# A change to a kernel

A Trainium2 kernel in raw Bass. Each change is traced through the code before it is run; then its result is given, and at the end why.

## The inputs

From the reference program:

~~~python
D_MODEL = 1024
BATCH = 1
SEQ = 512
DEPTH = 2
LRU_WIDTH = D_MODEL
LRU_BLOCKS = 8
LRU_BLOCK = LRU_WIDTH // LRU_BLOCKS
CONV_WIDTH = 4
LRU_C = 8.0
FOX_HEADS = 16
FOX_HEAD_DIM = D_MODEL // FOX_HEADS
FOX_WIDTH = FOX_HEADS * FOX_HEAD_DIM
FOX_BLOCK = 128
MLSTM_HEADS = 8
MLSTM_HEAD_DIM = D_MODEL // MLSTM_HEADS
MLSTM_WIDTH = MLSTM_HEADS * MLSTM_HEAD_DIM
MLSTM_CHUNK = 64
N_BRANCHES = 3
PEER_HEADS = 8
PEER_TOPK = 16
N_KEYS = 128
N_EXPERTS = N_KEYS * N_KEYS
PEER_QDIM = 256
PEER_HALF = PEER_QDIM // 2
PEER_BLOCK = 64
NORM_EPS = 1e-6
IN_SIZES = (LRU_WIDTH, 3 * FOX_WIDTH, FOX_HEADS, 3 * MLSTM_WIDTH, 2 * MLSTM_HEADS, MLSTM_WIDTH, N_BRANCHES * D_MODEL)
IN_COLS = LRU_WIDTH + 3 * FOX_WIDTH + FOX_HEADS + 3 * MLSTM_WIDTH + 2 * MLSTM_HEADS + MLSTM_WIDTH + N_BRANCHES * D_MODEL
kernel_name = 'hybrid_rglru_fox_mlstm_peer'
~~~

The reference program's inputs, by name, type and shape:

~~~text
x: float32 [1, 512, 1024]
norm1_w: float32 [2, 1024]
w_in: float32 [2, 1024, 11296]
lru_conv_w: float32 [2, 4, 1024]
lru_conv_b: float32 [2, 1024]
lru_wa: float32 [2, 8, 128, 128]
lru_ba: float32 [2, 1024]
lru_wx: float32 [2, 8, 128, 128]
lru_bx: float32 [2, 1024]
lru_lambda: float32 [2, 1024]
fox_fgate_b: float32 [2, 16]
mlstm_igate_b: float32 [2, 8]
mlstm_fgate_b: float32 [2, 8]
mlstm_norm_w: float32 [2, 1024]
merge_gate_b: float32 [2, 3072]
w_br_lru: float32 [2, 1024, 1024]
w_br_fox: float32 [2, 1024, 1024]
w_br_mlstm: float32 [2, 1024, 1024]
w_out: float32 [2, 1024, 1024]
norm2_w: float32 [2, 1024]
peer_wq: float32 [2, 1024, 2048]
peer_subkeys1: float32 [2, 128, 128]
peer_subkeys2: float32 [2, 128, 128]
peer_u: float32 [2, 16384, 1024]
peer_v: float32 [2, 16384, 1024]
final_norm_w: float32 [1024]
~~~

## The kernel

This version passes the check below. Parts that the changes do not touch are left out, as marked.

~~~python
from contextlib import ExitStack
from itertools import chain
import concourse.bass as bass
from concourse import mybir
import numpy as np
F32 = mybir.dt.float32
F32R = mybir.dt.float32r
I32 = mybir.dt.int32
U32 = mybir.dt.uint32
ALU = mybir.AluOpType
ACT = mybir.ActivationFunctionType
AX = mybir.AxisListType
ds = bass.ds
P = 128
SEQ = 512
D = 1024
DEPTH = 2
TT = SEQ // P
KC = D // P
EPS = 1e-6
FOX_H, FOX_D = 16, 64
ML_H, ML_D = 8, 128
CONV = 4
TOPK = 16
N_KEYS = 128
# ... lines 26 to 28 left out
C_LRU, C_FOX, C_FOXF = 0, D, D + 3 * D
C_ML = C_FOXF + FOX_H
C_MLI = C_ML + 3 * D
C_MLF = C_MLI + ML_H
C_O = C_MLF + ML_H
C_GATE = C_O + D
NROW = ML_H + FOX_H
I_ROW = 32
GATES = I_ROW + ML_H
DENSE = 3
# ... lines 39 to 45 stand in the diff
NG = 6
ROUNDS = dict(LRU=2, FV=2, MA=4, FQ=4, MV=2, MB=4, MO=2, MQ=4, MC=4, OUT=2, WQ=4, UE=NCHUNK // 4, VE=NCHUNK // 4)
NROUND = sum(ROUNDS.values())
ROUND0 = {p: sum(list(ROUNDS.values())[:n]) for n, p in enumerate(ROUNDS)}
NSTREAM = 4 * ROUND0["UE"]
LOADS = {p: n for p, n in ROUNDS.items() if p not in ("WQ", "UE")}
NLOAD = sum(LOADS.values())
LOAD0 = {p: sum(list(LOADS.values())[:n]) for n, p in enumerate(LOADS)}
DRAINS = {p: n for p, n in ROUNDS.items() if p != "VE"} | dict(ACC=1)
NDRAIN = sum(DRAINS.values())
# ... lines 56 to 62 stand in the diff
_at = 0
for _n, _w in (("conv_w", CONV * KC), ("conv_b", KC), ("ba", KC), ("bx", KC), ("gate_b", 3 * KC),
               ("lam", KC), ("nw", KC), ("fbias", 1), ("ibias", 1), ("sub", 2 * P), ("wgate", KC * GATES)):
# ... lines 66 to 69 left out
class Count:
    def __init__(self, sem, plan, credit=0):
        self.sem, self.plan, self.credit, self.start = sem, plan, credit, {}
        n = 0
        for phase, (iters, per) in plan.items():
            self.start[phase] = n
            n += iters * per
        self.total = n
    def at(self, L, phase, i, n):
        return L * self.total + i * self.plan[phase][1] + (self.start[phase] + n + self.credit)
class Chain:
    def __init__(self, eng, count, L, phase, i):
        self.eng, self.count, self.where, self.n = eng, count, (L, phase, i), 0
    def step(self, ins):
        ins.then_inc(self.count.sem, 1)
# ... lines 85 to 104 left out
def build(nc, x_in, w_stream, w_lru, pvec, nrows, fnorm, u_tab, v_tab, out):
    g_spill = nc.dram_tensor("g_spill", (NCHUNK // 4, P, 4 * ND), F32).ap()
    w_spill = nc.dram_tensor("w_spill", (NB, P, NCHUNK * WB), F32).ap()
    with ExitStack() as ctx:
        def sb(name, shape, dt=F32):
            return ctx.enter_context(nc.sbuf_tensor(name, shape, dt))
        def sem(name):
            return ctx.enter_context(nc.semaphore(name))
        bank = [ctx.enter_context(nc.psum_tensor(f"bank{b}", [P, SEQ], F32)) for b in range(2)]
# ... lines 114 to 116 left out
        vg_at = -(-nc.sbuf_base // 32) * 32
        vg = sb("vg", [P, 2 * KC, SEQ])
        hn_at = nc.sbuf_base
        hn = sb("hn", [P, TT, D])
        big_at = nc.sbuf_base
        big = sb("big", [P, 2 * KC, SEQ])
        att_at = nc.sbuf_base
# ... lines 124 to 129 stand in the diff
        y_lo = nc.alloc_sbuf_tensor_at("y_lo", [P, KC, SEQ], F32R, offset=big_at)
        m_hi = nc.alloc_sbuf_tensor_at("m_hi", [P, KC, SEQ], F32R, offset=vg_at)
        m_lo = nc.alloc_sbuf_tensor_at("m_lo", [P, KC, SEQ], F32R, offset=big_at + 4 * KC * SEQ)
        xT = sb("xT", [P, KC, SEQ], F32R)
        w_hi = [sb(f"w_hi{b}", [P, D], F32R) for b in range(2)]
        w_lo = [sb(f"w_lo{b}", [P, D], F32R) for b in range(2)]
        ring = [sb(f"ring{s}", [P, D]) for s in range(4)]
        pv = sb("pv", [P, PV_KEPT])
        nwb = sb("nwb", [P, D])
# ... lines 139 to 143 left out
        qk = sb("qk", [P, 4, SEQ])
# ... lines 145 to 151 left out
        iota_f = sb("iota_f", [P, TOPK])
# ... lines 153 to 158 left out
        iota_k = sb("iota_k", [P, N_KEYS])
# ... lines 160 to 172 left out
        vst = sb("vst", [P, TT, 2, P])
# ... lines 174 to 180 left out
        R = merged[:, 4:8, :]
        TI = og[:, 0:4, :]
        A = og[:, 4:8, :]
# ... lines 184 to 199 left out
        kval = bflat[:, 2048:2304].rearrange("p (g n) -> p g n", g=16)
        vals = bflat[:, 2304:3328].rearrange("p (t a n) -> p t a n", t=TT, n=TOPK)
        idxf = bflat[:, 3328:4352].rearrange("p (t a n) -> p t a n", t=TT, n=TOPK)
# ... lines 203 to 208 stand in the diff
        eqb = att[:, 1024:2048]
        tv = att[:, 2048:2176].rearrange("p (h n) -> p h n", h=PEER_H)
        posa = att[:, 2176:2304]
# ... lines 212 to 214 left out
        wts_s = att[:, 2816:2944]
# ... lines 216 to 219 left out
        posu = att[:, 3336:3464].bitcast(U32)
        posu2 = att[:, 3464:3720].bitcast(U32).rearrange("p (a n) -> p a n", a=2)
        vflat = vg[:, :, :].rearrange("p a n -> p (a n)")
# ... lines 223 to 232 stand in the diff
        cf = [att[:, n * ND:(n + 1) * ND] for n in range(2)]
        ch = [nc.alloc_sbuf_tensor_at(f"ch{n}", [P, ND], F32R, offset=att_at + 4 * (1024 + n * ND)) for n in range(2)]
        cl = [nc.alloc_sbuf_tensor_at(f"cl{n}", [P, ND], F32R, offset=big_at + 4 * (4 * ND + n * ND)) for n in range(2)]
        def pcol(name, a, b=None):
            c0 = PV_COLS[name][0]
            return pv[:, c0 + a:c0 + (a + 1 if b is None else b)]
# ... lines 239 to 250 left out
        proj_done = sem("proj_done")
        g_ready = [sem(f"g_ready{q}") for q in range(NG)]
        g_stored = [sem(f"g_stored{s}") for s in range(4)]
        g_loaded = [sem(f"g_loaded{z}") for z in range(2)]
# ... lines 255 to 261 stand in the diff
        pad_ready = sem("pad_ready")
        ms_final = sem("ms_final")
        sd_final = sem("sd_final")
# ... lines 265 to 267 left out
        work = [dict(N1=(1, 2), G=(1, int(b == 0)), LRU=(2, 2), COLS=(1, int(b >= 2)),
                     FQ=(4, (8, 8, 16, 22)[b]), MQ=(4, (4, 4, 6, 6)[b]), N2=(1, 2), WQ=(4, 1),
                     UT=(DENSE, int(b == 2)), UW=(WROUNDS, 2 * int(b < 2)), ACC=(1, 1))
                for b in range(4)]
        drained += [Count(drained_sem[4 + b], {p: n for p, n in work[b].items() if p != "UT"}, 1) for b in range(4)]
        filled = {4 + b: Count(sem(f"filled{4 + b}"), {p: n for p, n in work[b].items() if p != "ACC"}) for b in range(4)}
        one = lambda *names: {n: (1, 1) for n in names}
        layer_done = Count(sem("layer_done"), one("L"), 1)
        ms_ready = Count(sem("ms_ready"), one("N1", "N2"))
        sd_ready = Count(sem("sd_ready"), one("N1", "N2"))
        xh_ready = Count(sem("xh_ready"), dict(N1=(1, KC), N2=(1, KC)))
        split = dict(G=(1, 1), **{p: (n, 4) for p, n in ROUNDS.items() if p != "VE"})
        vsplit = dict(VE=(ROUNDS["VE"], 4))
        hi_done = Count(sem("hi_done"), split)
        split_ready = Count(sem("split_ready"), split)
        turned = Count(sem("turned"), dict(UE=(ROUNDS["UE"], 4)))
        vhi_done = Count(sem("vhi_done"), vsplit)
# ... lines 285 to 291 stand in the diff
        conv_done = Count(sem("conv_done"), dict(LRU=(2, 4)))
        la_ready = Count(sem("la_ready"), dict(LRU=(2, 1)))
        ea_ready = Count(sem("ea_ready"), dict(LRU=(2, 2)))
# ... lines 295 to 313 left out
        best_done = Count(sem("best_done"), dict(WQ=(4, 1)), 1)
        wsm_in = Count(sem("wsm_in"), dict(T=(TT, 1)))
# ... lines 316 to 321 stand in the diff
        cf_ready = Count(sem("cf_ready"), vsplit)
        ch_ready = Count(sem("ch_ready"), vsplit)
        cl_ready = Count(sem("cl_ready"), vsplit)
        dve_step = Count(sem("dve_step"), dict(
            N1=(1, 1), P=(1, 17), G=(1, 23), LRU=(2, 21), FQ=(4, 16), MQ=(4, 6),
            N2=(1, 5), WQ=(3, 82)))
        last_key_step = Count(sem("last_key_step"), dict(REST=(1, 88)))
        square_done = Count(sem("square_done"), dict(T=(TT, 1)), TT)
        choose_step = Count(sem("choose_step"), dict(T=(DENSE, 64)))
        sparse_step = Count(sem("sparse_step"), dict(S=(1, 68)))
        dve_total = dve_step.total
        def stand(eng):
            eng.sem_inc(waits_taken, 1)
# ... lines 335 to 340 left out
        def slots_done(L, phase, i, n):
            return 4 * rnd(L, phase, i) + (n + 4)
        block = ctx.enter_context(nc.Block())
        @block.sync
        def _(sp):
            sp.dma_start(x[:, :, :], x_in.rearrange("(t p) d -> p t d", p=P)).then_inc(x_loaded, 16)
            def load_round(L, r, src):
                for s in range(4):
                    sp.wait_ge(proj_done, 4 * (L * NROUND + r) + (s + 1))
                    sp.dma_start(ring[s][:, :], src(s)).then_inc(w_ready[s], 16)
            def query_round(L, i):
                for s in range(4):
                    sp.wait_ge(proj_done, slots_done(L, "WQ", i, s - 3))
                    src = w_stream[L * NSTREAM + (4 * i + (4 * ROUND0["WQ"] + s))].rearrange("(k b) n -> b k n", b=32)
                    for q in range(4):
                        sp.dma_start(ring[s][32 * q:32 * q + 32, :].rearrange("b (k n) -> b k n", k=4),
                                     src[:, :, 256 * q:256 * q + 256]).then_inc(wq_ready[s], 16)
# ... lines 358 to 368 stand in the diff
            def load_value(L, i, s):
                sp.dma_start(ring[s][:, :], v_tab[ds(L * N_KEYS * N_KEYS + 4 * P * i + s * P, P), :])\
                    .then_inc(w_ready[s], 16)
            def store_gelu(L, i, s):
                sp.wait_ge(drained_sem[s], drnd(L, "UE", i) + 2)
                sp.dma_start(g_spill[ds(i, 1), :, s * ND:(s + 1) * ND].rearrange("o p n -> (o p) n"), gst[s])\
                    .then_inc(g_stored[s], 16)
            def load_gelu(L, i, z):
                sp.dma_start(gin[z], g_spill[ds(i, 1), :, :].rearrange("o p (s n) -> (o p) s n", s=4))\
                    .then_inc(g_loaded[z], 16)
            def load_weights(i, q):
                sp.dma_start(win[q].rearrange("p b i t -> p b (i t)"),
                             w_spill[:, :, ds(4 * WB * i, 4 * WB)].rearrange("b p n -> p b n")).then_inc(w_loaded[q], 16)
            with sp.Fori(0, DEPTH) as L:
                with sp.Fori(0, ROUND0["WQ"]) as r:
                    load_round(L, r, lambda s: w_stream[L * NSTREAM + (4 * r + s)])
                with sp.Fori(0, ROUNDS["WQ"]) as i:
                    query_round(L, i)
# ... lines 387 to 395 stand in the diff
                    for z in range(2):
                        expert_round(L, 4 * b + (LEAD + 1 + 2 * z))
                        expert_round(L, 4 * b + (LEAD + 2 + 2 * z))
                        for w in range(2):
                            sp.wait_ge(drained_sem[4 + w], drained[4 + w].at(L, "UW", 4 * b, 4 * z + 4))
                            stand(sp)
                        sp.dma_start(w_spill[ds(2 * b + z, 1), :, :].rearrange("o p n -> (o p) n"), wst_at[z])\
                            .then_inc(w_stored[z], 16)
                for i in range(LEAD + 1 + WROUNDS, ROUNDS["UE"]):
                    expert_round(L, i)
                for z in range(2):
                    sp.wait_ge(w_stored[z], 16 * (NB // 2) * (L + 1) + 16)
                load_weights(0, 0)
                for s in range(4):
                    sp.wait_ge(g_stored[s], 16 * ROUNDS["UE"] * (L + 1))
                load_gelu(L, 0, 0)
                load_gelu(L, 1, 1)
# ... lines 413 to 419 stand in the diff
                    load_value(L, 0, s)
                for s in range(4):
                    store_gelu(L, ROUNDS["UE"] - 1, s)
                for s in range(4):
                    sp.wait_ge(proj_done, slots_done(L, "VE", 1, s - 3))
                    load_value(L, 1, s)
                for s in range(4):
                    sp.wait_ge(g_stored[s], 16 * ROUNDS["UE"] * (L + 1) + 16)
                stand(sp)
                def value_round(i, y, weights=True):
                    sp.wait_ge(cf_ready.sem, cf_ready.at(L, "VE", i, -4))
# ... lines 431 to 433 left out
                    for s in range(4):
                        sp.wait_ge(proj_done, slots_done(L, "VE", i, s - 3))
# ... lines 436 to 441 left out
            sp.wait_ge(layer_done.sem, DEPTH + 1)
            sp.dma_start(nwb[:, :], fnorm.partition_broadcast(P)).then_inc(fnw_loaded, 16)
            for t in range(TT):
                sp.wait_ge(out_ready, t + 1)
                sp.dma_start(out[t * P:(t + 1) * P, :], hn[:, t, :]).then_inc(out_done, 16)
            sp.wait_ge(out_done, 16 * TT)
        @block.gpsimd
        def _(pool):
# ... lines 450 to 454 left out
            nc.gpsimd.iota(iota_i[:, :], pattern=[[1, TOPK]], base=0, channel_multiplier=0).then_inc(pool_step, 1)
            nc.gpsimd.iota(iota_ki[:, :], pattern=[[1, N_KEYS]], base=0, channel_multiplier=0).then_inc(pool_step, 1)
# ... lines 457 to 463 left out
            nc.gpsimd.tensor_copy(iota_f[:, :], iota_i[:, :]).then_inc(consts_ready, 1)
            nc.gpsimd.tensor_copy(iota_k[:, :], iota_ki[:, :]).then_inc(consts_ready, 1)
# ... lines 466 to 470 left out
            def gather(L, table, n):
                if n >= NG:
                    pool.wait_ge(g_used.sem, g_used.at(L, "U", 0, n - NG + 1))
                stand(pool)
                nc.gpsimd.indirect_dma_start(
                    out=grow[n % NG], out_offset=None, in_=table,
                    in_offset=bass.IndirectOffsetOnAxis(ap=eidx[:, n % SLOTS:n % SLOTS + 1], axis=0))\
                    .then_inc(g_ready[n % NG], 16)
            def expert_low(L, r, s):
                pool.wait_ge(hi_done.sem, hi_done.at(L, "UE", r, s + 1))
# ... lines 481 to 493 left out
            def split_round(L, ph, i, slots=range(4)):
                for s in slots:
                    if ph == "WQ":
                        pool.wait_ge(wq_ready[s], 64 * (ROUNDS["WQ"] * L + i) + 64)
                    else:
                        pool.wait_ge(w_ready[s], loaded(L, ph, i))
                    pool.wait_ge(proj_done, slots_done(L, ph, i, s - 1))
# ... lines 501 to 504 left out
            with pool.Fori(0, DEPTH) as L:
# ... lines 506 to 512 left out
                with pool.Fori(0, 4) as i:
# ... lines 514 to 516 left out
                    nc.gpsimd.tensor_copy(sel[0:NROW, :, :], ident[0:NROW, ds(4 * i + ML_H, 4)]
                                          .unsqueeze(2).to_broadcast([NROW, 4, P])).then_inc(sel_ready.sem, 1)
# ... lines 519 to 522 left out
                with pool.Fori(0, 4) as i:
# ... lines 524 to 526 left out
                    stand(pool)
                    nc.gpsimd.tensor_copy(sel[:, 0:2, :], head_hot[:, ds(2 * i, 2)]
                                          .unsqueeze(2).to_broadcast([M_AT + ML_H, 2, P])).then_inc(sel_ready.sem, 1)
                    for s in range(4):
                        pool.wait_ge(drained[s].sem, drained[s].at(L, "MV", 1, 1))
                    stand(pool)
                    nc.gpsimd.tensor_copy(vst[:, :, :, :].rearrange("p t a n -> p t (a n)"),
                                          v_sb[:, :, ds(2 * P * i, 2 * P)]).then_inc(vst_ready.sem, 1)
                    split_round(L, "MQ", i, (2, 3))
                split_rounds(L, "MC")
                split_rounds(L, "OUT")
                split_rounds(L, "WQ")
                with pool.Fori(0, LEAD + 4) as r:
                    for c in range(4):
                        expert_low(L, r, c)
                pool.wait_ge(eidx_ready.sem, eidx_ready.at(L, "T", 0, 2))
                for n in range(NG):
                    gather(L, u_tab, n)
                n, used = NG, 0
                for c in range(4 * (LEAD + 4), 2 * NCHUNK):
                    if c < NCHUNK:
                        expert_low(L, c // 4, c % 4)
                    elif c % 2 == 0:
                        value_low(L, c // 4 - ROUNDS["UE"], c % 4)
                    for _ in range(used):
                        if n < 2 * SLOTS:
                            gather(L, u_tab if n < SLOTS else v_tab, n)
                            n += 1
                    used = ROWS[c]
                assert n == 2 * SLOTS
        @block.tensor
        def _(pe):
# ... lines 559 to 563 left out
            def transpose_norm(L, ph):
                for c in range(KC):
                    b = 4 + c % 4
                    fill_wait(b, L, ph, 0, c // 4)
                    for t in range(TT):
                        if c == 0:
                            pe.wait_ge(hn_ready.sem, hn_ready.at(L, ph, 0, t + 1))
# ... lines 571 to 589 left out
            def project(L, ph, i, s, x, low_wait=lambda: None):
                pe.wait_ge(split_ready.sem, split_ready.at(L, ph, i, s + 1))
                pe.wait_ge(drained_sem[s], drnd(L, ph, i) + 1)
                high_low(bank[s][:, :], lambda c: [w[s % 2][:, c * P:(c + 1) * P] for w in (w_hi, w_lo)], x, low_wait)\
                    .then_inc(proj_done, 1)
            def project_tokens(L, ph, i, hi, lo):
                for s in range(4):
# ... lines 597 to 608 left out
                    mm.then_inc(proj_done, 1)
# ... lines 610 to 620 left out
            with pe.Fori(0, DEPTH) as L:
# ... lines 622 to 624 left out
                high_low(bank[4][0:GATES, :], lambda c: [w[0][:, c * GATES:(c + 1) * GATES] for w in (w_hi, w_lo)],
                         x_parts(xl_mix), lambda: low_wait(L, "N1")).then_inc(filled[4].sem, 1)
# ... lines 627 to 782 left out
                    pe.wait_ge(hi_done.sem, hi_done.at(L, "UE", i, s + 1))
                    pe.wait_ge(drained_sem[(s + 2) % 4], drnd(L, "UE", i) + 1 + s // 2)
# ... lines 785 to 789 left out
                    pe.wait_ge(split_ready.sem, split_ready.at(L, "UE", i, s + 1))
# ... lines 791 to 795 left out
                    pe.wait_ge(drained_sem[s], drnd(L, "UE", 0) + 1)
# ... lines 797 to 801 left out
                    pe.wait_ge(chosen.sem, chosen.at(L, "T", d, 1))
# ... lines 803 to 805 left out
                        pe.wait_ge(hot_ready.sem, hot_ready.at(L, "UW", 8 * d, 0))
# ... lines 807 to 814 left out
                            pe.wait_ge(hot_ready.sem, hot_ready.at(L, "UW", k + 8 * d, s + 1))
# ... lines 816 to 849 left out
                last = ROUNDS["VE"] - 1
# ... lines 851 to 859 left out
        def _(act):
# ... lines 861 to 890 left out
            with act.Fori(0, DEPTH) as L:
                act.wait_ge(layer_done.sem, layer_done.at(L, "L", 0, 0))
# ... lines 893 to 898 left out
                act.wait_ge(hn_ready.sem, hn_ready.at(L, "N1", 0, TT))
# ... lines 900 to 902 left out
                    tile = lp[:, 0, :] if ph == "P" else rows[:, 1, :]
# ... lines 904 to 938 left out
                with act.Fori(0, 4) as i:
                    for s in range(4):
                        proj_wait(L, "FQ", i, s)
                        nc.scalar.activation(qk[:, s, :], bank[s][:, :], ACT.Copy,
                                             scale=FOX_D ** -0.5 if s % 2 == 0 else 1.0)\
# ... lines 944 to 946 left out
                    for kind, u in fox_steps():
# ... lines 948 to 965 left out
                        if kind == "Y":
                            act.wait_ge(filled[7].sem, filled[7].at(L, "FQ", i, n7 + 1))
                            nc.scalar.copy(yT[:, 2 * i + u, :], bank[7][:, :]).then_inc(drained_sem[7], 1)
# ... lines 969 to 988 left out
                with act.Fori(0, 4) as i:
# ... lines 990 to 992 left out
                    for s in range(4):
                        proj_wait(L, "MQ", i, s)
                        nc.scalar.activation(qk[:, s, :], bank[s][:, :], ACT.Copy,
                                             scale=ML_D ** -0.5 if s % 2 == 1 else 1.0)\
                            .then_inc(drained_sem[s], 1)
                        if s in (1, 2):
# ... lines 999 to 1002 left out
                            nc.scalar.copy(gb, bank[6][:, :]).then_inc(drained_sem[6], 1)
# ... lines 1004 to 1009 left out
                            for k in range(TT):
                                gs = gcol[:, k, ds(2 * i + p, 1)]
                                if k < TT - 1:
                                    nc.scalar.activation(E[:, p, k, P:SEQ - k * P], gb[:, (k + 1) * P:], ACT.Exp,
                                                         scale=-1.0, bias=gs)
                                nc.scalar.activation(E[:, p, k, 0:P], gdm[:, k, :], ACT.Exp, scale=-1.0, bias=gs)\
                                    .then_inc(dec_ready.sem, 1)
                    for p in range(2):
                        act.wait_ge(filled[6].sem, filled[6].at(L, "MQ", i, 3 + 2 * p))
                        nc.scalar.copy(hh[:, p, :], bank[6][:, :]).then_inc(drained_sem[6], 1)
# ... lines 1020 to 1031 left out
                    nc.scalar.copy(y_hi[:, ds(2 * i, 2), :], yT[:, ds(2 * i, 2), :]).then_inc(y_hi_ready.sem, 1)
                merge_gates(L, "MC", 2)
                evac_norm(L, "N2")
                with act.Fori(0, 4) as i:
                    for s in range(4):
                        proj_wait(L, "WQ", i, s)
                        nc.scalar.copy(qk[:, s, :], bank[s][:, :]).then_inc(drained_sem[s], 1)
# ... lines 1039 to 1044 left out
                def soft(t, w):
                    act.wait_ge(wsm_in.sem, wsm_in.at(L, "T", t, 1))
                    nc.scalar.activation(w, w, ACT.Exp).then_inc(wsm_out.sem, 1)
                def expert_high(i, s):
                    act.wait_ge(turned.sem, turned.at(L, "UE", i, s + 1))
                    act.wait_ge(proj_done, slots_done(L, "UE", i, s - 1))
                    nc.scalar.copy(w_hi[s % 2][:, :], ring[2 + s % 2][:, :]).then_inc(hi_done.sem, 1)
                def value_high(i, s):
                    act.wait_ge(w_ready[s], loaded(L, "VE", i))
                    act.wait_ge(proj_done, slots_done(L, "VE", i, s - 1))
                    nc.scalar.copy(w_hi[s % 2][:, :], ring[s][:, :]).then_inc(vhi_done.sem, 1)
                def gelu_of(i, s):
                    act.wait_ge(proj_done, slots_done(L, "UE", i, s + 1))
                    act.wait_ge(g_stored[s], 16 * (L * ROUNDS["UE"] + i) + 16)
                    nc.scalar.activation(gst[s], bank[s % 2][:, 0:ND], ACT.Gelu_apprx_tanh).then_inc(drained_sem[s], 1)
                def weights_out(k, s):
                    b, z, at = 4 + s % 2, k // 2 % 2, 16 * (k % 2) + 4 * s
                    if at == 0:
                        act.wait_ge(w_stored[z], 4 * (L * WROUNDS + k // 4 * 4) + 16)
# ... lines 1064 to 1071 stand in the diff
                            value_high(0, s - 2)
# ... lines 1073 to 1079 stand in the diff
                    expert_high(0, s)
                with act.Fori(0, LEAD - 1) as i:
                    round_of(i)
                soft(0, wts)
                round_of(LEAD - 1, tile=0)
                for d in range(DENSE):
                    for y in range(8):
                        if y == 7 and d == 0:
# ... lines 1088 to 1095 stand in the diff
                def coef_high(i, s):
                    act.wait_ge(cf_ready.sem, cf_ready.at(L, "VE", i, s + 1))
                    act.wait_ge(proj_done, slots_done(L, "VE", i, s - 1))
                    nc.scalar.copy(ch[s % 2][:, :], cf[s % 2]).then_inc(ch_ready.sem, 1)
# ... lines 1100 to 1106 left out
                act.wait_ge(g_used.sem, g_used.at(L, "V", 0, 0))
# ... lines 1108 to 1113 left out
        def _(dve):
            V = nc.vector
            dve.sem_inc(proj_done, 4)
# ... lines 1117 to 1135 left out
            def norm(L, ph, a):
                c = Chain(dve, dve_step, L, ph, 0)
                if a == 0:
                    dve.wait_ge(square_done.sem, square_done.at(L, "T", 0, 0))
# ... lines 1140 to 1148 left out
                for t in range(TT):
                    if a == 0:
                        ins = scale_rows(t, nwb[:, :])
                    else:
                        for q in range(4):
                            ins = scale_block(t, q)
                    ins.then_inc(hn_ready.sem, 1)
# ... lines 1156 to 1179 left out
            def merge(L, ph):
                with dve.Fori(0, 4) as i:
                    for j in range(2):
                        dve.wait_ge(proj_done, slots_done(L, ph, i, 3 + j))
# ... lines 1184 to 1201 left out
            with dve.Fori(0, DEPTH) as L:
# ... lines 1203 to 1211 left out
                dve.wait_ge(zexp_out.sem, zexp_out.at(L, "P", 0, 1))
# ... lines 1213 to 1254 left out
                with dve.Fori(0, 2) as i:
                    c = Chain(dve, dve_step, L, "LRU", i)
                    for k in range(CONV):
                        for s in range(4):
# ... lines 1259 to 1261 left out
                            src = xpad[:, ds(4 * i + s, 1), k:k + SEQ]
# ... lines 1263 to 1265 left out
                            else:
                                ins = V.scalar_tensor_tensor(out=xc[:, s, :], in0=src, scalar=w, in1=xc[:, s, :],
# ... lines 1268 to 1274 left out
                    for s in range(4):
                        b = 4 + 2 * (s % 2)
                        dve.wait_ge(drained_sem[b], drained[b].at(L, "LRU", i, s // 2 + 1))
                        ins = V.tensor_scalar(R[:, s, :], R[:, s, :], 1.0, dcol(nsp, 4 * i + s), ALU.add, ALU.mult)
# ... lines 1279 to 1294 left out
                    for s in range(4):
                        ins = V.tensor_tensor_scan(yT[:, 4 * i + s, :], A[:, s, :], TI[:, s, :], 0.0, ALU.mult, ALU.add)
# ... lines 1297 to 1400 left out
                with dve.Fori(0, 2) as i:
                    dve.wait_ge(proj_done, slots_done(L, "OUT", i, 4))
# ... lines 1403 to 1420 left out
                def best_keys(c, i, t0, t1):
                    yield from top16(c, keys, kval, kidx, [TT * s + t for s in range(4) for t in range(t0, t1)])
                    for dst, src in ((vals, kval), (idxf, kidx)):
                        by_tile = src.rearrange("p (s t) n -> p t s n", t=TT)
                        c.step(V.tensor_copy(dst[:, t0:t1, ds(4 * i, 4), :],
                                             by_tile[:, t0:t1, :, :]))
                    c.wait()
                    stand(dve)
                    yield
                LAST = ROUNDS["WQ"] - 1
# ... lines 1431 to 1442 left out
                last_keys = Chain(dve, last_key_step, L, "REST", 0)
                full = [P, HH, TOPK, TOPK]
                small = [P, PEER_H, TOPK]
                def choose(t, w):
# ... lines 1447 to 1450 left out
                    for part in range(2):
# ... lines 1452 to 1468 left out
                        if part == 0 and t:
                            last = 0 if sparse else t - 1
                            dve.wait_ge(filled[6].sem, filled[6].at(L, "UT", last, 1))
# ... lines 1472 to 1478 stand in the diff
                            c.step(V.tensor_tensor(eq4, eq4, i4[:, hs, half, :].unsqueeze(2).to_broadcast(full), ALU.mult))
                            c.wait()
# ... lines 1481 to 1484 left out
                        if sparse:
                            c.step(V.tensor_scalar(e2[:, ks], e2[:, ks], first_expert[:, :], None, ALU.add))
                            c.wait()
                            V.scalar_tensor_tensor(out=eidx[:, ks], in0=e1[:, ks], scalar=float(N_KEYS), in1=e2[:, ks],
                                                   op0=ALU.mult, op1=ALU.add).then_inc(eidx_ready.sem, 1)
                        yield
                    w3 = w.rearrange("p (h n) -> p h n", h=PEER_H)
                    V.tensor_tensor(w3, tv, tv[:, :, 0:1].to_broadcast(small), ALU.subtract).then_inc(wsm_in.sem, 1)
                    yield
                    dve.wait_ge(wsm_out.sem, wsm_out.at(L, "T", (0, 2, 3, 1)[t], 1))
# ... lines 1495 to 1498 left out
                    ins = V.tensor_tensor(w3, w3, ssum.unsqueeze(2).to_broadcast(small), ALU.mult)
                    if sparse:
                        c.step(ins)
                        c.wait()
                        dve.wait_ge(gact_ready.sem, gact_ready.at(L, "V", 0, 1))
                        c.step(V.tensor_tensor(coef, gact, wts_s, ALU.mult))
                        c.wait()
                    else:
                        ins.then_inc(chosen.sem, 1)
                    c.close()
                    yield
                KEYS_PIECES = 6
                PIECES = 2 * 14 + 2
                BEFORE_SOFT = PIECES - 1
                def advance(pieces, count):
# ... lines 1514 to 1530 stand in the diff
                    advance(first, pieces[n - 2])
                    turn(n)
                def one_hots(k, s):
                    b, at = s % 2, 16 * (k % 8) + 4 * s
# ... lines 1535 to 1553 stand in the diff
                def add_row(n):
                    dve.wait_ge(g_ready[(SLOTS + n) % NG], landed(SLOTS + n))
                    dve.wait_ge(g_used.sem, g_used.at(L, "V", 0, n))
                    V.scalar_tensor_tensor(out=pair[:, :], in0=grow[(SLOTS + n) % NG], scalar=coef[:, n:n + 1],
                                           in1=pair[:, :] if n else x[:, SP_T, :], op0=ALU.mult, op1=ALU.add)\
                        .then_inc(g_used.sem, 1)
                used = 0
                sparse_choice = choose(SP_T, wts_s)
                upto = KEYS_PIECES + BEFORE_SOFT
                pieces = [shares(upto, 16), [0] * 16 + shares(upto, 14) + [0, 1], [0] * 32 + shares(upto, 30) + [0, 1]]
                choices = [chain(best_keys(last_keys, LAST, SP_T, SP_T + 1), sparse_choice),
                           chain(best_keys(last_keys, LAST, 1, 2), choose(1, wts)),
                           chain(best_keys(last_keys, LAST, 2, 3), choose(2, wts))]
                for n in range(4 * LEAD, NCHUNK):
                    turn(n)
                    j = n - 4 * LEAD
                    if j < 4 * WROUNDS:
                        one_hots(j // 4, j % 4)
                    for choice, steps in zip(choices, pieces):
                        advance(choice, sum(steps[j:j + 1]))
                    for _ in range(ROWS[n]):
                        dot(used)
                        used += 1
# ... lines 1577 to 1579 left out
                def coefs(i, s):
                    q = i % 4
                    dve.wait_ge(g_loaded[i % 2], 16 * (L * (ROUNDS["VE"] // 2) + i // 2 + 1))
                    dve.wait_ge(w_loaded[q], 16 * (L * (ROUNDS["VE"] // 4) + i // 4 + 1))
# ... lines 1584 to 1588 left out
                def coefs_low(i, s):
                    dve.wait_ge(ch_ready.sem, ch_ready.at(L, "VE", i, s + 1))
                    dve.wait_ge(proj_done, slots_done(L, "VE", i, s - 1))
# ... lines 1592 to 1597 left out
                used = 0
# ... lines 1599 to 1613 left out
                dve.wait_ge(proj_done, slots_done(L, "VE", ROUNDS["VE"] - 1, 4))
# ... lines 1615 to 1617 left out
                dve.wait_ge(g_used.sem, g_used.at(L, "V", 0, SLOTS))
                V.tensor_copy(x[:, SP_T, :], pair[:, :]).then_inc(drained_sem[2], 1)
                dve.wait_ge(drained_sem[2], drnd(L, "ACC", 0) + 2)
                dve.sem_inc(drained_sem[3], 1)
                square_sum(SP_T).then_inc(square_done.sem, 1)
# ... lines 1623 to 1683 left out
    for L in range(DEPTH):
# ... lines 1685 to 1695 left out
        both = np.stack([np.asarray(lru_wa[L]), np.asarray(lru_wx[L])], axis=1)
# ... lines 1697 to 1713 left out
~~~

## The check

Each version is built for the chip and then run in the instruction-level simulator with its race detector on. The run must end, and the outputs must be finite and agree with the reference within bounds. A version can fail by a data race, a semaphore race, a deadlock, NaN or inf, wrong values, a read of memory that it has not written, or a refusal by the build. The simulator fills memory that was never written with NaN and refuses most reads of bytes that still belong to an earlier tile. The race detector takes semaphore waits and drains, with what follows from them, as order. Queue order serves between TensorE's matmuls and transposes, except in the row-tile case below; on another engine it does not order a compute instruction's write after an earlier compute instruction's read, whatever the distance. It also counts as data races, when nothing orders them, two engines on one PSUM bank and 32-partition quadrant, reads included; two matmuls from different row tiles of one tiling mode into one bank and quadrant; and two Pool instructions in which different Q7 cores both read or both write the same 16 partitions, the cores being counted from each operand's start partition. A wait on an engine's compute instruction covers its earlier compute instructions. Most reads of SBUF or PSUM bytes last written under another tensor's name are refused, padding included.

## Change 1, to the kernel above

~~~diff
--- before.py
+++ after.py
@@ -39,7 +39,7 @@
 ND = DENSE * P
 SP_T = TT - 1
 NCHUNK = N_KEYS
-LEAD = 4
+LEAD = 6
 WROUNDS = 8 * DENSE
 WB = 32
 NB = ND // WB
@@ -56,7 +56,7 @@
 DRAIN0 = {p: sum(list(DRAINS.values())[:n]) for n, p in enumerate(DRAINS)}
 def shares(total, over):
     return [total * (k + 1) // over - total * k // over for k in range(over)]
-ROWS = [0] * (4 * LEAD + 16) + shares(8, 16) + shares(24, 32) + shares(62, 32) + shares(34, 16) \
+ROWS = [0] * (4 * LEAD + 14) + shares(18, 18) + shares(40, 32) + shares(54, 32) + shares(16, 8) \
     + [0] * 4 + shares(SLOTS, NCHUNK - 4)
 assert len(ROWS) == 2 * NCHUNK and sum(ROWS[:NCHUNK]) == SLOTS
 PV_COLS = {}
@@ -124,6 +124,7 @@
         att = sb("att", [P, 8192])
         xl_mix = nc.alloc_sbuf_tensor_at("xl_mix", [P, TT, D], F32R, offset=hn_at)
         xl_peer = nc.alloc_sbuf_tensor_at("xl_peer", [P, TT, D], F32R, offset=vg_at)
+        x_last = nc.alloc_sbuf_tensor_at("x_last", [P, D], F32, offset=vg_at + 4 * SP_T * D)
         x = sb("x", [P, TT, D])
         y_hi_lru = nc.alloc_sbuf_tensor_at("y_hi_lru", [P, KC, SEQ], F32R, offset=att_at)
         y_hi = nc.alloc_sbuf_tensor_at("y_hi", [P, KC, SEQ], F32R, offset=vg_at + 4 * KC * SEQ)
@@ -203,6 +204,7 @@
         kidx = bflat[:, 4352:4608].bitcast(U32).rearrange("p (g n) -> p g n", g=16)
         eidx = bflat[:, 4608:4736].bitcast(U32)
         grow = [hn[:, n, :] for n in range(3)] + [bflat[:, 5120 + n * D:5120 + (n + 1) * D] for n in range(3)]
+        raw = [ring[0], ring[1], hn[:, SP_T, :], x_last]
         HH = PEER_H // 2
         HS = SLOTS // 2
         cand = att[:, 0:1024].rearrange("p (h n) -> p h n", h=HH)
@@ -223,10 +225,11 @@
         wst_at = [vflat[:, 4096:8192], att[:, 4096:8192]]
         wst = [a.rearrange("p (i t) -> p i t", t=WB) for a in wst_at]
         win = [a[:, at:at + 4 * ND].rearrange("p (b i t) -> p b i t", b=NB, t=WB) for a in wst_at for at in (0, 2048)]
-        hot = qk[:, :, :].rearrange("p (z b) n -> p z b n", z=2)
-        hot2 = [hot[:, 0, b, :].rearrange("p (t n) -> p t n", n=N_KEYS) for b in range(2)]
-        hot1 = [hot[:, 1, b, :].rearrange("p (t n) -> p t n", n=N_KEYS) for b in range(2)]
+        hot = [qk[:, 2 * b:2 * b + 2, :].rearrange("p z (t n) -> p z t n", n=N_KEYS) for b in range(2)]
+        hot1, hot2 = ([hot[b][:, z, :, :] for b in range(2)] for z in range(2))
         pickT = bank[6][:, 0:3 * P].rearrange("p (a k) -> p a k", a=3)
+        pickw = vst[:, 0, 0, :]
+        iota_p = bank[6][:, 3 * P:4 * P]
         gst = [gst_all[:, n * ND:(n + 1) * ND] for n in range(4)]
         gin = [qk[:, :, :].rearrange("p a n -> p (a n)")[:, 0:4 * ND].rearrange("p (s n) -> p s n", s=4),
                bflat[:, 0:4 * ND].rearrange("p (s n) -> p s n", s=4)]
@@ -255,7 +258,7 @@
         w_stored = [sem(f"w_stored{z}") for z in range(2)]
         w_loaded = [sem(f"w_loaded{q}") for q in range(4)]
         wq_ready = [sem(f"wq_ready{s}") for s in range(4)]
-        u_ready = [sem(f"u_ready{z}") for z in range(2)]
+        u_ready = [sem(f"u_ready{s}") for s in range(4)]
         out_done = sem("out_done")
         out_ready = sem("out_ready")
         waits_taken = sem("waits_taken")
@@ -285,7 +288,7 @@
         vlo_ready = [Count(sem(f"vlo_ready{b}"), dict(VE=(ROUNDS["VE"], 2))) for b in range(2)]
         y_hi_ready = Count(sem("y_hi_ready"), dict(LRU=(2, 1), FQ=(4, 2), MQ=(4, 1), MC=(4, 1)))
         y_lo_ready = Count(sem("y_lo_ready"), dict(LRU=(1, 1), FQ=(4, 1), MQ=(4, 1), MC=(4, 1)))
-        hn_ready = Count(sem("hn_ready"), dict(N1=(1, TT), N2=(1, TT + 1)))
+        hn_ready = Count(sem("hn_ready"), dict(N1=(1, TT), N2=(1, TT + 2)))
         zexp_in = Count(sem("zexp_in"), one("P", "G"))
         zexp_out = Count(sem("zexp_out"), one("P", "G"))
         rows_ready = Count(sem("rows_ready"), dict(G=(1, 3)))
@@ -316,6 +319,8 @@
         wsm_out = Count(sem("wsm_out"), dict(T=(TT, 1)))
         chosen = Count(sem("chosen"), dict(T=(DENSE, 1)))
         eidx_ready = Count(sem("eidx_ready"), dict(T=(1, 2)))
+        pickw_ready = Count(sem("pickw_ready"), dict(T=(DENSE, 1)))
+        ones_ready = Count(sem("ones_ready"), dict(UW=(WROUNDS, 4)))
         hot_ready = Count(sem("hot_ready"), dict(UW=(WROUNDS, 4)))
         g_used = Count(sem("g_used"), dict(U=(1, SLOTS), V=(1, SLOTS)))
         gact_ready = Count(sem("gact_ready"), one("V"))
@@ -358,11 +363,11 @@
             def load_expert(L, i, s):
                 src = u_tab[ds(L * N_KEYS * N_KEYS + 4 * P * i + s * P, P), :].rearrange("(e a) d -> a e d", a=32)
                 for q in range(4):
-                    sp.dma_start(ring[s % 2][32 * q:32 * q + 32, :].rearrange("a (e d) -> a e d", e=4),
-                                 src[:, :, 256 * q:256 * q + 256]).then_inc(u_ready[s % 2], 16)
+                    sp.dma_start(raw[s][32 * q:32 * q + 32, :].rearrange("a (e d) -> a e d", e=4),
+                                 src[:, :, 256 * q:256 * q + 256]).then_inc(u_ready[s], 16)
             def expert_round(L, i, store=True):
                 for s in range(4):
-                    sp.wait_ge(turned.sem, turned.at(L, "UE", i, s - 1))
+                    sp.wait_ge(turned.sem, turned.at(L, "UE", i, s - 3))
                     load_expert(L, i, s)
                     if store:
                         store_gelu(L, i - 1, s)
@@ -387,9 +392,9 @@
                 for s in range(2):
                     sp.wait_ge(split_ready.sem, split_ready.at(L, "UE", 0, s - 3))
                     load_expert(L, 0, s)
-                for s in range(2, 4):
-                    sp.wait_ge(turned.sem, turned.at(L, "UE", 0, s - 1))
-                    load_expert(L, 0, s)
+                load_expert(L, 0, 2)
+                sp.wait_ge(proj_done, slots_done(L, "UE", 0, 0))
+                load_expert(L, 0, 3)
                 with sp.Fori(1, LEAD + 1) as i:
                     expert_round(L, i)
                 with sp.Fori(0, NB // 2) as b:
@@ -413,7 +418,7 @@
                 for i in range(1, 4):
                     load_weights(i, i)
                 for s in range(2):
-                    sp.wait_ge(turned.sem, turned.at(L, "UE", ROUNDS["UE"] - 1, s + 3))
+                    sp.wait_ge(turned.sem, turned.at(L, "UE", ROUNDS["UE"] - 1, s + 1))
                     load_value(L, 0, s)
                 for s in range(2, 4):
                     sp.wait_ge(split_ready.sem, split_ready.at(L, "UE", ROUNDS["UE"] - 1, s + 1))
@@ -1064,8 +1069,21 @@
                     act.wait_ge(filled[b].sem, filled[b].at(L, "UW", k, s // 2 + 1))
                     nc.scalar.copy(wst[z][:, :, at:at + 4].rearrange("p i t -> p t i"),
                                    bank[b][:, :].rearrange("p (t i) -> p t i", t=4)).then_inc(drained_sem[b], 1)
-                def round_of(i, last=False, weights=lambda s: None, tile=DENSE):
-                    for s in range(4):
+                def scale_hot(k, s):
+                    b, at = s % 2, 16 * (k % 8) + 4 * s
+                    if k % 8 == 0 and s == 0:
+                        act.wait_ge(filled[6].sem, filled[6].at(L, "UT", k // 8, 1))
+                        nc.scalar.copy(pickw, pickT[:, 2, :]).then_inc(pickw_ready.sem, 1)
+                        act.wait_ge(pickw_ready.sem, pickw_ready.at(L, "T", k // 8, 1))
+                    act.wait_ge(ones_ready.sem, ones_ready.at(L, "UW", k, s + 1))
+                    for j in range(4):
+                        ins = nc.scalar.activation(hot1[b][:, j, :], hot1[b][:, j, :], ACT.Copy,
+                                                   scale=pickw[:, at + j:at + j + 1])
+                    ins.then_inc(hot_ready.sem, 1)
+                def round_of(i, last=False, k=None, tile=DENSE):
+                    for s in range(4):
+                        if k is not None:
+                            scale_hot(k, s)
                         if s < 2:
                             expert_high(i, s + 2)
                         elif last:
@@ -1073,7 +1091,8 @@
                         elif s == 2 or tile == DENSE:
                             expert_high(i + 1, s - 2)
                         gelu_of(i, s)
-                        weights(s)
+                        if k is not None:
+                            weights_out(k, s)
                     if tile < DENSE:
                         expert_high(i + 1, 1)
                 for s in range(2):
@@ -1088,8 +1107,7 @@
                             soft(1, wts_s)
                         if y == 7 and d < DENSE - 1:
                             soft(d + 2, wts)
-                        round_of(LEAD + 8 * d + y, weights=lambda s: weights_out(8 * d + y, s),
-                                 tile=DENSE if y < 7 else d + 1)
+                        round_of(LEAD + 8 * d + y, k=8 * d + y, tile=DENSE if y < 7 else d + 1)
                 with act.Fori(LEAD + WROUNDS, ROUNDS["UE"] - 1) as i:
                     round_of(i)
                 round_of(ROUNDS["UE"] - 1, last=True)
@@ -1472,7 +1490,7 @@
                         for half, (pos, e) in enumerate(((posa, e1), (posb, e2))):
                             eq3 = eqb.rearrange("p (k n) -> p k n", n=TOPK)
                             c.step(V.tensor_tensor(eq3, pos[:, ks].unsqueeze(2).to_broadcast([P, HS, TOPK]),
-                                                   iota_f[:, :].unsqueeze(1).to_broadcast([P, HS, TOPK]), ALU.is_equal))
+                                                   iota_p[:, 0:TOPK].unsqueeze(1).to_broadcast([P, HS, TOPK]), ALU.is_equal))
                             c.wait()
                             yield
                             eq4 = eqb.rearrange("p (h k n) -> p h k n", h=HH, n=TOPK)
@@ -1514,17 +1532,19 @@
                     for _ in range(count):
                         next(pieces)
                 def turn(n):
-                    dve.wait_ge(u_ready[n % 2], 64 * (NCHUNK // 2 * L + n // 2 + 1))
+                    dve.wait_ge(u_ready[n % 4], 64 * (NCHUNK // 4 * L + n // 4 + 1))
                     dve.wait_ge(split_ready.sem, split_ready.at(L, "UE", 0, n - 1))
                     V.transpose(ring[2 + n % 2][:, :].rearrange("p (c e a) -> p c e a", c=KC, e=4),
-                                ring[n % 2][:, :].rearrange("p (e c b) -> p c e b", e=4, b=32)).then_inc(turned.sem, 1)
+                                raw[n % 4][:, :].rearrange("p (e c b) -> p c e b", e=4, b=32)).then_inc(turned.sem, 1)
                 turn(0)
                 keys_wait(LAST)
                 for s in range(2, 4):
                     dve.wait_ge(drained_sem[s], drnd(L, "UE", 0) + 1)
+                V.tensor_copy(iota_p, iota_k[:, :]).then_inc(hn_ready.sem, 1)
                 V.scalar_tensor_tensor(out=pair[:, :], in0=x[:, SP_T, :], scalar=stat[:, 3, SP_T:SP_T + 1], in1=nwb[:, :],
                                        op0=ALU.mult, op1=ALU.mult).then_inc(hn_ready.sem, 1)
                 turn(1)
+                dve.wait_ge(hn_ready.sem, hn_ready.at(L, "N2", 0, TT + 2))
                 first = chain(best_keys(last_keys, LAST, 0, 1), choose(0, wts))
                 pieces = shares(KEYS_PIECES + BEFORE_SOFT, 4 * LEAD - 4) + [0, 1]
                 for n in range(2, 4 * LEAD):
@@ -1535,19 +1555,16 @@
                     dve.wait_ge(filled[4 + b].sem, filled[4 + b].at(L, "UW", k, s // 2))
                     if k % 8 == 0 and s == 0:
                         dve.wait_ge(filled[6].sem, filled[6].at(L, "UT", k // 8, 1))
-                    V.tensor_tensor(hot2[b], pickT[:, 1, at:at + 4].unsqueeze(2).to_broadcast([P, 4, N_KEYS]),
-                                    iota_k[:, :].unsqueeze(1).to_broadcast([P, 4, N_KEYS]), ALU.is_equal)
-                    for j in range(4):
-                        ins = V.scalar_tensor_tensor(
-                            out=hot1[b][:, j, :], in0=iota_k[:, :], scalar=pickT[:, 0, at + j:at + j + 1],
-                            in1=pickT[:, 2, at + j:at + j + 1].to_broadcast([P, N_KEYS]), op0=ALU.is_equal, op1=ALU.mult)
-                    ins.then_inc(hot_ready.sem, 1)
+                    for z in range(2):
+                        ins = V.tensor_tensor(hot[b][:, z, :, :], pickT[:, z, at:at + 4].unsqueeze(2).to_broadcast([P, 4, N_KEYS]),
+                                              iota_p.unsqueeze(1).to_broadcast([P, 4, N_KEYS]), ALU.is_equal)
+                    ins.then_inc(ones_ready.sem, 1)
                 def landed(n):
                     return 16 * (L * -(-(2 * SLOTS - n % NG) // NG) + n // NG + 1)
                 def dot(n):
                     dve.wait_ge(g_ready[n % NG], landed(n))
                     if n == 0:
-                        dve.wait_ge(hn_ready.sem, hn_ready.at(L, "N2", 0, TT + 1))
+                        dve.wait_ge(hn_ready.sem, hn_ready.at(L, "N2", 0, TT + 2))
                     V.scalar_tensor_tensor(out=grow[n % NG], in0=grow[n % NG], scalar=1.0, in1=pair[:, :],
                                            op0=ALU.mult, op1=ALU.mult, accum_out=actv[:, n:n + 1])\
                         .then_inc(g_used.sem, 1)
~~~

### Trace

1. The diff, hunk by hunk.
   - `LEAD` goes from 4 to 6, and `ROWS` is re-shared.
   - `x_last` is a new F32 name over `vg` at row `SP_T`.
   - `raw` has four landing buffers for expert rows: `ring[0]`, `ring[1]`, `hn[:, 3, :]`, `x_last`.
   - `hot`, `hot1`, `hot2` are laid out again in `qk`. `pickw` is new in `vst`. `iota_p` is new in `bank[6]`, columns 384 to 511.
   - `u_ready` grows to four semaphores, `hn_ready` N2 to TT + 2, and `pickw_ready` and `ones_ready` are new.
   - The SP loads use `raw[s]` with relaxed `turned` waits. The first loads and the first value loads change their waits.
   - ACT gains `scale_hot`, which scales `hot1` by `pickw` and raises `hot_ready`. `round_of` takes `k`.
   - `choose` reads `iota_p` in place of `iota_f`.
   - DVE `turn` reads `raw[n % 4]`; outside `turn`, DVE writes `iota_p` and waits for both N2 increments.
   - `one_hots` builds both one-hots from `pickT` and `iota_p` and raises `ones_ready`. `dot` waits for TT + 2.

2. Row counts. The list begins with 4*6 + 14 = 38 zeros, then 18 + 32 + 32 + 8 entries, which makes 128 = NCHUNK, with 18 + 40 + 54 + 16 = 128 rows. With 4 + 124 more the list is 256 long. If SLOTS is 128, as `eidx` being 128 wide suggests, both parts of the assertion hold.

3. Ring of four raw buffers. `expert_round` waits `turned` at `s - 3`, so load n follows turn n - 4, the last reader of `raw[n % 4]`. DVE waits 64*(32*L + n//4 + 1) on `u_ready[n % 4]`: n = 0 needs 64, n = 5 needs 128 on semaphore 1, n = 127 needs 64*32. Each load makes four increments of 16, and only one load per semaphore is in flight. The counts agree.

4. Is `hn[:, 3, :]` free at the first load? `grow` takes rows 0 to 2 of `hn`. The load of slot 2 stands after the wait on `split_ready` for the last WQ slots, so the N2 transposes that read `hn` are done before it through the WQ projections. The row is written whole before `turn(2)` reads it.

5. Is `x_last` safe over `xl_peer`? Its offset is `vg_at + 4 * 3 * 1024`, within row 3 of `xl_peer`. The load waits `slots_done(L, "UE", 0, 0)`, which is every WQ projection. UE serves 384 tokens, rows 0 to 2 if rows are token tiles; the lines that index `xl_peer` are left out. The read is under the new name, written by DMA first. `wst_at[0]` starts at 4096 words, past it.

6. Value loads. `ring[0]` and `ring[1]` last serve as raw for slots 124 and 125 of the layer, n % 4 = 0 and 1. The new wait `turned.at(..., s + 1)` in the last round is exactly those turns. Closed.

7. `iota_p` life. DVE writes it in bank 6 after `keys_wait(LAST)` and the drained waits; the earlier readers of bank 6 are before the WQ projections. `turn(1)` and then the wait for TT + 2 stand before `choose` begins. A later TensorE write to columns 0 to 383 with `first_mm` clears bits and not data, as the Trainium skill's PSUM page states, so the 128 iota columns survive.

8. Does TensorE overwrite bank 6 while it is read? For d > 0 it waits `hot_ready.at(L, "UW", 8 * d, 0)`. ACT raises `hot_ready` after waiting `ones_ready`, which DVE raises after its reads of `pickT`. So earlier reads by both engines precede transposes d. `choose(2)` waits for the filled count of UT 1 in its first part, before it reads `iota_p`.

9. Chain of `hot`. DVE writes hot1 and hot2 and raises `ones_ready`; ACT scales hot1 and raises `hot_ready`; TensorE reads both. DVE rewrites buffer b after `filled[4 + b]` at `s // 2`. For k = 0, s = 2 that is one fill of bank 4, from s = 0. The `hot` ordering closes. `pickw` in `vst` is copied, then ACT waits `pickw_ready` before using it as a scale.

10. Do ACT and DVE meet in bank 6? ACT at k = 0, s = 0: `act.wait_ge(filled[6].sem, filled[6].at(L, "UT", k // 8, 1))`, then `nc.scalar.copy(pickw, pickT[:, 2, :])`, a read of bank 6, columns 256 to 383, on all partitions. DVE at k = 0, s = 0: `dve.wait_ge(filled[6].sem, filled[6].at(L, "UT", k // 8, 1))`, then a `tensor_tensor` whose inputs are `pickT[:, 0, 0:4]` and `iota_p`, both in bank 6. One TensorE increment releases both.

11. Could another edge order the pair? `pickw_ready` is waited on only by ACT. ACT waits `ones_ready` after the copy, so that edge does not put DVE first. DVE's `filled[4]` wait at `s // 2` = 0 is met by earlier work and implies nothing about the copy. Nothing in `one_hots` at s = 0 or 1 waits on ACT's copy. At k = 8 (d = 1) and k = 16 (d = 2) the same pair stands released by UT 1 and UT 2. The copy is unordered with DVE's bank 6 reads in `one_hots` at s = 1 three times a layer; those at s = 0 it follows, through the `turned` wait of `expert_high(i + 1, 1)` just before it. The PSUM page counts ScalarE-read with VectorE-read on one bank and quadrant as a collision, and the check counts reads too.

12. DVE input rule. The new one-hot instruction takes both tensor inputs from PSUM. The same page says that the second is then read as zeros with no error reported. If the simulator follows that, both one-hots compare with zero and the expert weights come out wrong. A refusal by the builder is possible, but no printed line shows one.

13. Deadlock. ACT at (k, s) needs `ones_ready` of (k, s), after turn n = 4*(6 + k) + s, which needs `split_ready` through slot n - 2. ACT has by then issued `expert_high` through n + 1. No cycle appears in the printed lines.

14. Weighing. The unordered ACT and DVE reads of bank 6 are certain on the printed waits and arise in the first layer, before outputs are compared. The two-PSUM operand would show as wrong values at the end or as a build refusal, the latter being the main rival. The forecast is a PSUM bank conflict reported as a data race.

Verdict before the run: it fails with a data race (chance of passing: 6 in 100).

### Result

The version was refused by the build.

~~~text
AssertionError: tensor_tensor: in0 and in1 cannot both be in PSUM; an instruction reads at most one non-scalar input from PSUM (copy one to SBUF first)
  line 1728, in kernel: build(nc, *args, out)
  line 1131, in build: @block.vector
  line 1588, in _: one_hots(j // 4, j % 4)
  line 1559, in one_hots: ins = V.tensor_tensor(hot[b][:, z, :, :], pickT[:, z, at:at + 4].unsqueeze(2).to_broadcast([P, 4, N_KEYS]),
~~~

## Trying a fix

Steps 12 and 10 found the two faults. Step 12: `in0` in the message is `pickT`, `in1` is `iota_p`, both in `bank[6]`; SBUF's `iota_k` must replace `iota_p` in `one_hots`. Step 10: the ACT copy into `pickw` is unordered with DVE's bank reads; moving it to DVE avoids a new wait.

~~~diff
--- before.py
+++ after.py
@@ -320,5 +320,4 @@
         chosen = Count(sem("chosen"), dict(T=(DENSE, 1)))
         eidx_ready = Count(sem("eidx_ready"), dict(T=(1, 2)))
-        pickw_ready = Count(sem("pickw_ready"), dict(T=(DENSE, 1)))
         ones_ready = Count(sem("ones_ready"), dict(UW=(WROUNDS, 4)))
         hot_ready = Count(sem("hot_ready"), dict(UW=(WROUNDS, 4)))
@@ -1072,8 +1071,4 @@
                 def scale_hot(k, s):
                     b, at = s % 2, 16 * (k % 8) + 4 * s
-                    if k % 8 == 0 and s == 0:
-                        act.wait_ge(filled[6].sem, filled[6].at(L, "UT", k // 8, 1))
-                        nc.scalar.copy(pickw, pickT[:, 2, :]).then_inc(pickw_ready.sem, 1)
-                        act.wait_ge(pickw_ready.sem, pickw_ready.at(L, "T", k // 8, 1))
                     act.wait_ge(ones_ready.sem, ones_ready.at(L, "UW", k, s + 1))
                     for j in range(4):
@@ -1556,7 +1551,8 @@
                     if k % 8 == 0 and s == 0:
                         dve.wait_ge(filled[6].sem, filled[6].at(L, "UT", k // 8, 1))
+                        V.tensor_copy(pickw, pickT[:, 2, :])
                     for z in range(2):
                         ins = V.tensor_tensor(hot[b][:, z, :, :], pickT[:, z, at:at + 4].unsqueeze(2).to_broadcast([P, 4, N_KEYS]),
-                                              iota_p.unsqueeze(1).to_broadcast([P, 4, N_KEYS]), ALU.is_equal)
+                                              iota_k[:, :].unsqueeze(1).to_broadcast([P, 4, N_KEYS]), ALU.is_equal)
                     ins.then_inc(ones_ready.sem, 1)
                 def landed(n):
~~~

Each one-hot now has one PSUM input, and in this phase the printed lines leave DVE as the only reader of `bank[6]`. `ones_ready` covers the earlier `pickw` copy. Its rewrite follows ACT's reads through `hot_ready`, TensorE and `filled[6]`. A DVE wait on `pickw_ready` would risk deadlock, since ACT first needs the next slot's turn. Left-out uses of `xl_peer`, `vst` and bank 6 remain the risk; a pass is more likely than not. Chance of passing: 70 in 100.

The patched version deadlocked.

~~~text
DeadlockException: Deadlock detected!
simulate(): machine quiescent with 6 timeline(s) still parked — deadlock:
  Core 0: PL waits for ACT, ACT waits for DVE, DVE waits for PL.
  The program has branches, so an instruction said to be still to come may never run.
  Core 0: PL is stuck at I-2558 (TensorTensor, kernel.py:485): hi_done (Sem162) is 176 and must be >= 177. ACT I-9917 (TensorCopy, kernel.py:1055) adds 1 on each pass of its loop, and ACT is stuck in that loop at I-10414; 156 more instructions would add to it.
  Core 0: ACT is stuck at I-10414 (RegisterAlu, just before kernel.py:1055): turned (Sem164) is 39 and must be >= 40. DVE I-14554 (StreamTranspose, kernel.py:1532) adds 1 on each pass of its loop, and DVE is stuck in that loop at I-15326; 127 more instructions would add to it.
[cut]
~~~

### A second try, on top of the first

The build error is gone; a schedule deadlock that it hid shows. `hi_done` stood at 137 before UE, so 176 means expert slots 0 to 38 are copied and Pool wants slot 39. ACT wants its turn: `turned` is 39 and must be 40. Pool runs `expert_low` over `LEAD + 4` = 10 rounds, slots 0 to 39, before its first gather. The change's `ROWS` has 4 * 6 + 14 = 38 zeros and then `shares(18, 18)`, so DVE likely stands in `dot(0)` at n = 38, waiting on `g_ready[0]`, before `turn(39)`. The sparse choice also takes the last pieces of its list only at j = 15, n = 39, and the gathers need `eidx_ready`. Both bounds ask for `4 * LEAD + 16` = 40 zeros, as the original had; sharing the 18 rows over 16 slots keeps length and sum.

~~~diff
--- before.py
+++ after.py
@@ -57,5 +57,5 @@
 def shares(total, over):
     return [total * (k + 1) // over - total * k // over for k in range(over)]
-ROWS = [0] * (4 * LEAD + 14) + shares(18, 18) + shares(40, 32) + shares(54, 32) + shares(16, 8) \
+ROWS = [0] * (4 * LEAD + 16) + shares(18, 16) + shares(40, 32) + shares(54, 32) + shares(16, 8) \
     + [0] * 4 + shares(SLOTS, NCHUNK - 4)
 assert len(ROWS) == 2 * NCHUNK and sum(ROWS[:NCHUNK]) == SLOTS
~~~

The first `dot` now comes at n = 40, after `turn(39)` and the last `eidx_ready`, so Pool can finish slot 39 and gather. The list still has 40 + 16 + 32 + 32 + 8 = 128 entries and 128 rows; no slot takes more than two, within the six-row ring. Remaining risks are later faults: the fourth raw buffer beside `xl_peer`, and `iota_p` read after the transposes into its bank. Chance of passing: 77 in 100.

The patched version passed the check.

The run confirms that the version builds, ends without a race and agrees with the reference; it was not run on a chip. The patch cures all three faults. It gives up the PSUM iota in `one_hots`, ACT's `pickw` copy and the first rows at slots 38 and 39. "Both bounds ask for `4 * LEAD + 16` = 40 zeros" is false: a row at n = 39 follows `turn(39)` and that slot's `advance`, so 39 suffice. That 39 was not run. That the last `eidx_ready` increment comes at n = 39 follows from `KEYS_PIECES`, `PIECES` and `shares(upto, 16)`, taken as the true counts of yields, some of which are left out. The message says that DVE waits for Pool, but its line on DVE's own wait is cut; that DVE stood in `dot(0)` is read from the code.

## Why change 1 failed

The rule is that a VectorE instruction takes at most one tensor input from PSUM, pointer scalars and the inputs of `max_index` and `match_replace` not counted; the build enforces it, and the Trainium skill's PSUM page gives it. Before the change `one_hots` compared `pickT` with `iota_k`, which comes from `sb("iota_k", ...)` in SBUF. The new `choose` line also reads `iota_p`, but beside `pos[:, ks]`. There `posa` is a slice of `att` in SBUF; the line of `posb` is left out, but the patched versions keep this `choose` line and were built, so it is legal.

The second rule is that no engine may wait for a gathered row while Pool's work ahead of that gather, or the gather itself, still needs something that the engine does only after the wait. With `LEAD` = 4, Pool's low parts ended at slot 31 and the old `ROWS` had 32 zeros followed by the zero that `shares(8, 16)` begins with. The first `dot` therefore came at n = 33, after every turn that Pool's lead needed.

On a chip. The build refuses this version, so no program exists and nothing reaches a chip.

The trace in hindsight. Step 12 reached the cause of the refusal and quoted the skill's rule, then put a refusal aside: "A refusal by the builder is possible, but no printed line shows one". Step 14 ranked the bank conflict of steps 10 and 11 first, calling it met "before outputs are compared". It did not weigh the stage: a refusal by the build precedes any race.

Steps 10 and 11 hold on the printed waits. No run tested ACT's copy alone, since the first try moved it to DVE together with the operand repair.

Step 2 holds: the old `ROWS`, whose first 128 entries sum to 8 + 24 + 62 + 34 = 128, passed the same assertion, so SLOTS is 128. But it checks only length and sum, not at which slot the first row falls. Step 13 follows only ACT, DVE and the split, and says "No cycle appears in the printed lines"; the second run met one, and the printed `expert_low` loop, the `ROWS` line and the wait in `dot` show it.

Step 7 is wrong that the earlier readers of bank 6 all come before the WQ projections: `work` has `WQ=(4, 1)` for each of banks 4 to 7, so bank 6 is also filled, and then read, in every WQ round. The body of `keys_wait` is left out; the patched version, which keeps the `iota_p` write in that place, passed the race detector.

To carry over. When a change moves a constant into PSUM, list for each VectorE instruction that reads it, `max_index` and `match_replace` apart, where the other tensor input lives; two PSUM tensors are refused at build, ahead of any race or wrong value. When it also moves a schedule constant, recount at which slot the first consumer waits, not only the length and sum of the list.
